# A change to a kernel

A Trainium2 kernel in raw Bass. Each change is traced through the code before it is run; then its result is given, and at the end why.

## The inputs

From the reference program:

~~~python
D_MODEL = 1024
BATCH = 1
SEQ = 512
DEPTH = 2
HEAD_DIM = 64
ATTN_HQ = 8
ATTN_HKV = 2
ATTN_GROUP = ATTN_HQ // ATTN_HKV
WINDOW = 128
ATTN_BLOCK = 128
ROT_DIM = HEAD_DIM // 4
ROPE_THETA = 500000.0
DN_H = 4
DN_DK = 64
DN_DV = 64
DN_CONV = 4
DN_CHUNK = 64
CV_GROUPS = 4
CV_C = CV_GROUPS * HEAD_DIM
CV_K = 31
ATTN_QW = ATTN_HQ * HEAD_DIM
ATTN_KVW = ATTN_HKV * HEAD_DIM
DN_KW = DN_H * DN_DK
DN_VW = DN_H * DN_DV
D_MIX = ATTN_QW + DN_VW + CV_C
IN_SIZES = (ATTN_QW, ATTN_KVW, ATTN_KVW, DN_KW, DN_KW, DN_VW, DN_H, DN_H, DN_VW, 2 * CV_C)
N_IN = ATTN_QW + 2 * ATTN_KVW + 2 * DN_KW + 2 * DN_VW + 2 * DN_H + 2 * CV_C
D_FF = 2816
N_EXPERTS = 8
TOP_K = 2
D_FF_EXPERT = 1024
N_DENSE = (DEPTH + 1) // 2
N_MOE = DEPTH // 2
EPS = 1e-6
kernel_name = 'hymba_style_swa_deltanet_conformer_moe_adaln'
~~~

The reference program's inputs, by name, type and shape:

~~~text
x: float32 [1, 512, 1024]
c: float32 [1, 1024]
positions: int32 [1, 512]
ada_w: float32 [2, 2, 1024, 3072]
ada_b: float32 [2, 2, 3072]
norm_mix_g: float32 [2, 1024]
norm_ffn_g: float32 [2, 1024]
w_in: float32 [2, 1024, 2312]
attn_sinks: float32 [2, 8]
dn_conv_w: float32 [2, 4, 768]
dn_a_log: float32 [2, 4]
dn_dt_bias: float32 [2, 4]
dn_norm_g: float32 [2, 64]
cv_dw_w: float32 [2, 31, 256]
cv_dw_b: float32 [2, 256]
cv_ln_g: float32 [2, 256]
cv_ln_b: float32 [2, 256]
w_out: float32 [2, 1024, 1024]
ffn_w_gate: float32 [1, 1024, 2816]
ffn_w_up: float32 [1, 1024, 2816]
ffn_w_down: float32 [1, 2816, 1024]
router_w: float32 [1, 1024, 8]
router_b: float32 [1, 8]
moe_w_gate: float32 [1, 8, 1024, 1024]
moe_w_up: float32 [1, 8, 1024, 1024]
moe_w_down: float32 [1, 8, 1024, 1024]
final_norm_g: float32 [1024]
~~~

## The kernel

This version passes the check below. Parts that the changes do not touch are left out, as marked.

~~~python
import numpy as np
import concourse.bass as bass
from concourse import mybir
from contextlib import ExitStack
F32 = mybir.dt.float32
F32R = mybir.dt.float32r
I32 = mybir.dt.int32
ALU = mybir.AluOpType
ACT = mybir.ActivationFunctionType
AX = mybir.AxisListType
P = 128
D = 1024
S = 512
DC = D // P
DEPTH = 2
HD = 64
HQ, HKV = 8, 2
ROT = HD // 4
DN_CONV, DN_CHUNK = 4, 64
NCH = S // DN_CHUNK
NU = 2 * NCH
CV_K = 31
D_FF = 2816
FC = D_FF // P
NE = 8
FE = 1024 // P
N_IN_TILES = 18
EPS = 1e-6
NEG = -1.0e30
Q0, K0, V0, DQ, DK, DV, DZ, CA, CB = 0, 4, 5, 6, 8, 10, 12, 14, 16
C_COLS = {}
# ... lines 32 to 38 left out
N_CONST = _at
P_COLS = {}
# ... lines 41 to 47 left out
N_PAR = _at
T_IN = [0, 70 + 16]
T_OUT = [18, 70 + 16 + 18]
T_GU0 = 26
T_DN0 = 70
T_MOE = 70 + 16 + 26
T_END = T_MOE + NE * 24
KD = FC // 2
U_IN = [1, 1 + 9 + 4 + 22 + 4]
U_OUT = [1 + 9, U_IN[1] + 9]
U_GU0 = U_OUT[0] + 4
U_DN0 = U_GU0 + 22
U_MOE = U_OUT[1] + 4
X_USES = [1, U_GU0, U_IN[1], U_MOE, U_MOE + NE * 12]
def constants():
    c = np.zeros((P, N_CONST), np.float32)
    def put(name, a):
        lo, hi = C_COLS[name]
        c[:a.shape[0], lo:hi] = a.reshape(a.shape[0], hi - lo)
# ... lines 67 to 83 left out
    lev = np.zeros((P, 6, P))
# ... lines 85 to 90 left out
    put("reset", np.tile((np.arange(S) % 64 != 0) * 1.0, (P, 1)))
# ... lines 92 to 105 left out
    put("rank", np.tile(8.0 - np.arange(8), (P, 1)))
    return c
def trunk(nc, xT, consts, params, pos, ada, w8, w11, outT):
    ctx = ExitStack()
    with ctx:
        def sb(name, shape, dt=F32, stack=ctx):
            return stack.enter_context(nc.sbuf_tensor(name, [P] + shape, dt))
        sems = {}
        def sem(name):
            if name not in sems:
                sems[name] = ctx.enter_context(nc.semaphore(name))
            return sems[name]
# ... lines 118 to 122 left out
        raw = sb("raw", [2, KD * P])
        whi = sb("whi", [2, KD * P], F32R)
        wlo = sb("wlo", [2, KD * P], F32R)
        mod = sb("mod", [96])
        sclg = sb("sclg", [4, DC])
        small = sb("small", [256])
        cosb = sb("cosb", [S])
        sinb = sb("sinb", [S])
        rstd = sb("rstd", [S])
        with ExitStack() as room:
            scr = sb("scr", [17 * 1024], stack=room)
            proj = sb("proj", [N_IN_TILES, S], stack=room)
        with ExitStack() as room:
            adar = sb("adar", [4, DC * 256], stack=room)
            posi = sb("posi", [S], I32, stack=room)
            ang = sb("ang", [4, S], stack=room)
            cact = sb("cact", [2 * DC], stack=room)
        with ExitStack() as room:
            ghi = sb("ghi", [FC, S], F32R, stack=room)
            glo = sb("glo", [FC, S], F32R, stack=room)
            sg = sb("sg", [S], stack=room)
            gt = sb("gt", [S], stack=room)
        with ExitStack() as room:
            sb("experts_hidden", [FE, S], stack=room)
            comb = sb("comb", [NE, S], stack=room)
            combt = sb("combt", [S], stack=room)
            combm = sb("combm", [S], stack=room)
            logit = sb("logit", [4 * NE * 8], stack=room)
        h = scr[:, 0:DC * S].rearrange("p (c s) -> p c s", c=DC)
        ps = ctx.enter_context(nc.psum_tensor("ps", [P, 8, 512], F32))
        def C(name, rows=P):
            lo, hi = C_COLS[name]
            return cst[0:rows, lo:hi]
        def PR(name, n=0, w=1, rows=P):
            lo, _ = P_COLS[name]
            return par[0:rows, lo + n:lo + n + w]
        def unit(n, w=1):
            return scr[:, n * 1024:(n + w) * 1024]
        def cmp(ap):
            return ap.rearrange("p (u j) -> p u j", u=NU)
        def bdv(ap):
            return ap.rearrange("p (u a j) -> p u a j", u=NU, a=2)
        def lhs(ap, u):
            return ap[:, u * P:(u + 1) * P]
        def two(b):
            return ps[:, b:b + 2, :].rearrange("p b (u j) -> p (b u) j", j=64)
        def over2(ap):
            return ap.unsqueeze(2).broadcast_to([P, NU, 2, 64])
        def mask4(m):
            return m.rearrange("p (a j) -> p a j", a=2).unsqueeze(1).broadcast_to([P, NU, 2, 64])
        def col(ap16):
            return ap16.unsqueeze(2).broadcast_to([P, NU, 64])
        QA, KA, VA, GCJ, BJ, ET, LT, AT, VB = (unit(n) for n in (0, 1, 2, 3, 4, 5, 6, 7, 8))
        KBD, VBD, KBG, KG = unit(9, 2), unit(11, 2), unit(13, 2), unit(15, 2)
        TT, TC = unit(3), unit(4)
        MT, TTBD, XBD = unit(9, 2), unit(11, 2), unit(1, 2)
        UC, WBD = unit(5), unit(13, 2)
        ST, STBD = unit(3)[:, 0:128], unit(3)[:, 256:512]
        VN, VNBD = unit(4)[:, 0:128], unit(4)[:, 256:512]
        gcI, bI, egl, t16, sI, kgI = (small[:, n * 16:n * 16 + 16] for n in range(6))
        mx, negm, esk, den, rden, rsum = (small[:, 96 + n * 8:104 + n * 8] for n in range(6))
        SM = unit(0, 2).rearrange("p (h k) -> p h k", h=8)
        EX = unit(2, 2).rearrange("p (h k) -> p h k", h=8)
        PT = unit(4).rearrange("p (c k q) -> p c k q", c=4, k=2)
        VTOK = unit(5)[:, 0:512].rearrange("p (n d) -> p n d", n=4)
        ROTT = unit(6, 3)[:, 0:5 * S].rearrange("p (c s) -> p c s", c=5)
        BA = unit(14)[0:8, 0:512]
        BROW = unit(14)[0:8, 512:1024]
        GROW = unit(15)[0:8, 0:512]
        GTMP = unit(15)[0:8, 512:1024]
        block = ctx.enter_context(nc.Block())
        @block.sync
        def _(sp):
            sp.dma_start(cst[:], consts).then_inc(sem("inputs_in"), 16)
            sp.dma_start(par[:], params).then_inc(sem("inputs_in"), 16)
            sp.dma_start(x[:], xT.rearrange("(c p) s -> p c s", p=P)).then_inc(sem("inputs_in"), 16)
            sp.dma_start(posi[:], pos.partition_broadcast(P)).then_inc(sem("inputs_in"), 16)
            def load_ada(i, j, first=False):
                if not first:
                    sp.wait_ge(sem("ada_used"), 4 * i + j - 3)
                sp.dma_start(adar[:, j, :], ada[bass.ds(4 * i + j, 1), :, :].rearrange("a p n -> p (a n)"))\
                    .then_inc(sem(f"ada_in{j}"), 16)
            for j in range(4):
                load_ada(0, j, True)
            with sp.Fori(1, 12) as i:
                for j in range(4):
                    load_ada(i, j)
            def load_tile(src, n, slot, g, width):
                sp.wait_ge(sem("lo_ready"), g - 1)
                sp.dma_start(raw[:, slot, 0:width], src[bass.ds(n, 1), :, :].rearrange("a p n -> p (a n)"))\
                    .then_inc(sem(f"tile_in{slot}"), 16)
            for j in range(2):
                sp.dma_start(raw[:, j, 0:DC * P], w8[j, :, :]).then_inc(sem(f"tile_in{j}"), 16)
            with sp.Fori(1, T_DN0 // 2) as i:
                for j in range(2):
                    load_tile(w8, 2 * i + j, j, 2 * i + j, DC * P)
            with sp.Fori(0, 8) as i:
                for j in range(2):
                    load_tile(w11, 2 * i + j, j, 2 * i + j + T_DN0, KD * P)
            with sp.Fori(0, (T_END + 2 - T_DN0 - 16) // 2) as i:
                for j in range(2):
                    load_tile(w8, 2 * i + j + T_DN0, j, 2 * i + j + T_DN0 + 16, DC * P)
            sp.wait_ge(sem("out_ready"), DC)
            sp.dma_start(outT.rearrange("(c p) s -> p c s", p=P), h).then_inc(sem("stored"), 16)
            sp.wait_ge(sem("stored"), 16)
        @block.gpsimd
        def _(pool):
            for name in ("bank_free0", "bank_free1", "glo_ready"):
                pool.sem_inc(sem(name), 1)
        @block.tensor
        def _(pe):
            pe.wait_ge(sem("inputs_in"), 64)
            pe.wait_ge(sem("cact_ready"), 1)
            def ada_group(i, j):
                for m in range(2):
                    for k in range(DC):
                        ins = pe.matmul(ps[:, 7, bass.ds(8 * i + 2 * j + m, 1)],
                                        adar[:, j, k * 256 + m * P:k * 256 + m * P + P],
                                        cact[:, k:k + 1], start=(k == 0), stop=(k == DC - 1))
                ins.then_inc(sem("ada_used"), 1)
            with pe.Fori(0, 12) as i:
                for j in range(4):
                    pe.wait_ge(sem(f"ada_in{j}"), 16 * i + 16)
                    ada_group(i, j)
            def squares(s):
                pe.wait_ge(sem("sq_ready"), s + 1)
                for k in range(DC):
                    ins = pe.matmul(ps[:, 2, :], C("ones"), h[:, k, :], start=(k == 0), stop=(k == DC - 1))
                ins.then_inc(sem("ssum_ready"), 1)
            def tile(g, slot, b, rhs_hi, rhs_lo, k0, kn, start, stop):
                pe.wait_ge(sem("lo_ready"), g + 1)
                n = 0
                for k in range(kn):
                    w_hi = whi[:, slot, k * P:(k + 1) * P]
                    w_lo = wlo[:, slot, k * P:(k + 1) * P]
                    for a, r in ((w_hi, rhs_hi), (w_hi, rhs_lo), (w_lo, rhs_hi)):
                        ins = pe.matmul(ps[:, b, :], a, r[:, k0 + k, :], start=(start and n == 0),
                                        stop=(stop and n == 3 * kn - 1))
                        n += 1
                ins.then_inc(sem("tile_done"), 1)
            def pairs(iters, g0, u0, rhs_hi, rhs_lo, base=0, ubase=0, hidden=None):
                with pe.Fori(0, iters) as i:
                    for j in range(2):
                        if hidden is not None and j == 0:
                            pe.wait_ge(sem("glo_ready"), hidden)
                        pe.wait_ge(sem(f"bank_free{j}"), u0 + ubase + i)
                        tile(g0 + base + 2 * i + j, j, j, rhs_hi, rhs_lo, 0, DC, True, True)
            def h_ready(s):
                pe.wait_ge(sem("h_ready"), 8 * s + 8)
            for layer in range(DEPTH):
# ... lines 273 to 331 left out
                for hp in range(2):
                    ins = pe.matmul(ps[:, hp, :], C("selg", 8)[:, hp * P:(hp + 1) * P], GROW, start=True, stop=True)
                ins.then_inc(sem("rows_spread"), 1)
                pe.wait_ge(sem("kv_bd_ready"), 2 * v)
                pe.wait_ge(sem("bj_ready"), v)
                pe.wait_ge(sem("gcj_ready"), 2 * v)
                for u in range(NU):
                    o = slice((u % 8) * 64, (u % 8) * 64 + 64)
                    c = slice(u * 64, u * 64 + 64)
                    pe.matmul(ps[:, u // 8, o], lhs(KBD, u), KA[:, c], start=True, stop=True)
                    pe.matmul(ps[:, 2 + u // 8, o], lhs(KBD, u), QA[:, c], start=True, stop=True)
                    pe.matmul(ps[:, 4 + u // 8, o], lhs(KBD, u), C("istk"), start=True, stop=True)
                    ins = pe.matmul(ps[:, 6 + u // 8, o], lhs(VBD, u), C("istk"), start=True, stop=True)
                ins.then_inc(sem("gram_done"), 1)
                for lv in range(1, 6):
                    m = 5 * layer + lv - 1
                    pe.wait_ge(sem("tt_ready"), 5 * layer + lv)
                    for u in range(NU):
                        ins = pe.matmul(ps[:, u // 8, (u % 8) * 64:(u % 8) * 64 + 64], lhs(TTBD, u), C("istk"),
                                        start=True, stop=True)
                    ins.then_inc(sem("t_done"), 1)
                    pe.wait_ge(sem("tc_ready"), m + 1)
                    pe.wait_ge(sem("mt_ready"), m + 1)
                    for u in range(NU):
                        ins = pe.matmul(ps[:, 2 + u // 8, (u % 8) * 64:(u % 8) * 64 + 64], lhs(MT, u),
                                        TC[:, u * 64:u * 64 + 64], start=True, stop=True)
                    ins.then_inc(sem("x_done"), 1)
                    pe.wait_ge(sem("xbd_ready"), m + 1)
                    for u in range(NU):
                        ins = pe.matmul(ps[:, 4 + u // 8, (u % 8) * 64:(u % 8) * 64 + 64], lhs(XBD, u),
                                        TT[:, u * 64:u * 64 + 64], start=True, stop=True)
                    ins.then_inc(sem("yt_done"), 1)
                pe.wait_ge(sem("tt_final"), v)
                for u in range(NU):
                    o = slice((u % 8) * 64, (u % 8) * 64 + 64)
                    c = slice(u * 64, u * 64 + 64)
                    pe.matmul(ps[:, u // 8, o], lhs(TTBD, u), VB[:, c], start=True, stop=True)
                    ins = pe.matmul(ps[:, 2 + u // 8, o], lhs(KBG, u), TT[:, c], start=True, stop=True)
                ins.then_inc(sem("uw_done"), 1)
                for n in range(NCH):
# ... lines 372 to 378 left out
                    for hp in range(2):
                        u = hp * 8 + n
                        ins = pe.matmul(ps[:, 5, hp * 64:hp * 64 + 64], lhs(KG, u), VN[:, hp * 64:hp * 64 + 64],
                                        start=True, stop=True)
                    ins.then_inc(sem("kv_done"), 1)
                    for hp in range(2):
                        u = hp * 8 + n
                        pe.matmul(ps[:, 6 + hp, n * 64:n * 64 + 64], STBD[:, hp * P:(hp + 1) * P], QA[:, u * 64:u * 64 + 64],
                                  start=True, stop=False)
                        ins = pe.matmul(ps[:, 6 + hp, n * 64:n * 64 + 64], VNBD[:, hp * P:(hp + 1) * P],
                                        AT[:, u * 64:u * 64 + 64], start=False, stop=True)
                    ins.then_inc(sem("o_done"), 1)
                pe.wait_ge(sem("osq_ready"), v)
                for hp in range(2):
                    ins = pe.matmul(ps[:, hp, :], C("bones"), unit(9)[:, hp * S:(hp + 1) * S], start=True, stop=True)
                ins.then_inc(sem("oss_done"), 1)
                pe.wait_ge(sem("cv_ready"), v)
                for n in range(2):
                    ins = pe.matmul(ps[:, 2, :], C("ones"), proj[:, 6 + n, :], start=(n == 0), stop=(n == 1))
                ins.then_inc(sem("cmean_done"), 1)
                pe.wait_ge(sem("csq_ready"), v)
                for n in range(2):
                    ins = pe.matmul(ps[:, 3, :], C("ones"), proj[:, CB + n, :], start=(n == 0), stop=(n == 1))
                ins.then_inc(sem("cvar_done"), 1)
                pe.wait_ge(sem("ylo_ready"), v)
                pairs(4, T_OUT[layer], U_OUT[layer], hhi, hlo)
                squares(2 * layer + 1)
                h_ready(2 * layer + 1)
                if layer == 0:
                    pairs(FC, T_GU0, U_GU0, hhi, hlo)
                    pe.wait_ge(sem("glo_ready"), 1 + FC)
                    with pe.Fori(0, 4) as i:
                        for j in range(2):
                            pe.wait_ge(sem(f"bank_free{j}"), U_DN0 + i)
# ... lines 413 to 434 left out
        def _(act):
            count = {}
            def mark(ins, name, n=1):
                count[name] = count.get(name, 0) + n
                ins.then_inc(sem(name), 1)
                act.wait_ge(sem(name), count[name])
            def split(slot, g, use, width=DC * P):
                act.wait_ge(sem(f"tile_in{slot}"), use)
                if not (isinstance(g, int) and g < 2):
                    act.wait_ge(sem("tile_done"), g - 1)
                act.activation(whi[:, slot, 0:width], raw[:, slot, 0:width], ACT.Copy).then_inc(sem("hi_ready"), 1)
            def use_of(g_half):
                return 16 * g_half + 16
            def norm(s):
# ... lines 449 to 456 left out
                for k in range(DC):
                    act.wait_ge(sem("hn_ready"), 8 * s + k + 1)
                    mark(act.activation(h[:, k, :], h[:, k, :], ACT.Identity, scale=sclg[:, s, k:k + 1],
                                        bias=mod[:, s * 24 + k:s * 24 + k + 1]), "hs_ready")
                    act.activation(hhi[:, k, :], h[:, k, :], ACT.Copy).then_inc(sem("hhi_ready"), 1)
            act.wait_ge(sem("inputs_in"), 64)
            act.activation(cact[:, 0:DC], PR("c", 0, DC), ACT.Silu).then_inc(sem("cact_ready"), 1)
            act.wait_ge(sem("ang_ready"), 2)
            act.activation(sinb[:], ang[:, 2, :], ACT.Sin).then_inc(sem("sincos"), 1)
# ... lines 466 to 469 left out
            for layer in range(DEPTH):
# ... lines 471 to 481 left out
                for n in range(4):
# ... lines 483 to 493 left out
                    for a in range(2):
# ... lines 495 to 497 left out
                        act.activation(PT[:, :, lo // P:2, :],
                                       ps[:, 4:6, :].rearrange("p b (c k q) -> p (b c) k q", c=2, k=2)[:, :, lo // P:2, :],
                                       ACT.Copy).then_inc(sem("pt_ready"), 1)
                act.wait_ge(sem("dconv_done"), v)
                mark(act.activation(unit(0, 3), unit(0, 3), ACT.Silu), "dsilu_ready")
                mark(act.activation(proj[:, DZ:DZ + 2, :], proj[:, DZ:DZ + 2, :], ACT.Silu), "zsilu_ready")
                act.activation(proj[:, CB:CB + 2, :], proj[:, CB:CB + 2, :], ACT.Sigmoid).then_inc(sem("csig_ready"), 1)
                act.activation(unit(9, 2), unit(0, 2), ACT.Square).then_inc(sem("dn_sq_ready"), 1)
                act.wait_ge(sem("rows_in"), v)
# ... lines 507 to 514 left out
                act.activation(GTMP, GTMP, ACT.Ln, bias=1.0).then_inc(sem("g_ln"), 1)
                act.activation(small[0:8, 200:201], PR("alog", layer, 1, 8), ACT.Exp).then_inc(sem("g_ln"), 1)
                act.wait_ge(sem("rows_spread"), v)
                act.activation(BJ, ps[:, 6:8, :].rearrange("p b n -> p (b n)"), ACT.Copy).then_inc(sem("bj_ready"), 1)
                act.wait_ge(sem("dift_ready"), v)
                act.activation(ET, ET, ACT.Exp).then_inc(sem("et_ready"), 1)
                act.wait_ge(sem("gci_ready"), v)
                act.activation(t16, gcI, ACT.Exp).then_inc(sem("egi_ready"), 1)
                act.activation(egl, cmp(GCJ)[:, :, 63], ACT.Exp).then_inc(sem("egi_ready"), 1)
                act.activation(kgI, kgI, ACT.Exp).then_inc(sem("egi_ready"), 1)
                act.wait_ge(sem("gram_done"), v)
                act.wait_ge(sem("gram_read"), v)
                act.activation(KA, GCJ, ACT.Exp).then_inc(sem("egj_ready"), 1)
                for lv in range(1, 6):
                    act.wait_ge(sem("t_done"), 5 * layer + lv)
                    act.wait_ge(sem("tt_ready"), 5 * layer + lv)
                    act.activation(TC, ps[:, 0:2, :].rearrange("p b n -> p (b n)"), ACT.Copy).then_inc(sem("tc_ready"), 1)
                act.wait_ge(sem("uw_done"), v)
                act.activation(UC, ps[:, 0:2, :].rearrange("p b n -> p (b n)"), ACT.Copy).then_inc(sem("uc_ready"), 1)
                act.wait_ge(sem("o_done"), NCH * v)
                act.activation(unit(9), ps[:, 6:8, :].rearrange("p b n -> p (b n)"), ACT.Square).then_inc(sem("osq_ready"), 1)
                act.wait_ge(sem("oss_done"), v)
                act.activation(unit(10), ps[:, 0:2, :].rearrange("p b n -> p (b n)"), ACT.Sqrt, scale=1.0 / 64,
                               bias=C("eps")).then_inc(sem("orms_ready"), 1)
                act.wait_ge(sem("cxc_ready"), v)
                act.activation(proj[:, CB:CB + 2, :], proj[:, 6:8, :], ACT.Square).then_inc(sem("csq_ready"), 1)
                act.wait_ge(sem("cvar_done"), v)
                act.activation(rstd[:], ps[:, 3, :], ACT.Sqrt, scale=1.0 / 256, bias=C("eps")).then_inc(sem("crms_ready"), 1)
                act.wait_ge(sem("cn_ready"), v)
                for n in range(2):
                    mark(act.activation(proj[:, 6 + n, :], proj[:, 6 + n, :], ACT.Silu,
                                        scale=PR("lng", layer * 2 + n), bias=PR("lnb", layer * 2 + n)), "cy_ready")
                act.wait_ge(sem("yd_ready"), v)
                act.activation(hhi[:], proj[:, 0:8, :], ACT.Copy).then_inc(sem("yhi_ready"), 1)
                g0 = T_OUT[layer]
                with act.Fori(0, 4) as i:
# ... lines 551 to 553 left out
                def gate_up(g0, k0, u0, off=0, uoff=0):
                    def step(i, j, width):
                        split(j, g0 + off + 2 * i + j + 2, 16 * i + 8 * (g0 + off) + 32, width)
                    def one(i, width):
                        step(i, 0, width)
                        act.wait_ge(sem("tile_done"), g0 + off + 2 * i + 1)
                        act.wait_ge(sem("bank_free1"), u0 + uoff + i)
                        act.activation(sg[:], ps[:, 0, :], ACT.Silu).then_inc(sem("bank_free0"), 1)
                        step(i, 1, width)
                        if layer == 0:
                            act.wait_ge(sem("bank_free1"), u0 + uoff + i + 1)
                        else:
                            act.wait_ge(sem("gt_ready"), k0 - FC + i + 1)
                        act.activation(ghi[:, bass.ds(i, 1), :], gt[:].unsqueeze(1), ACT.Copy).then_inc(sem("ghi_ready"), 1)
                    return one
                if layer == 0:
# ... lines 570 to 591 left out
        def _(dve):
            count = {}
            here = [0]
            def link(ins):
                here[0] += 1
                ins.then_inc(sem("dve_step"), 1)
                dve.wait_ge(sem("dve_step"), here[0])
            def mark(ins, name):
                count[name] = count.get(name, 0) + 1
                ins.then_inc(sem(name), 1)
                dve.wait_ge(sem(name), count[name])
            def tt(out, a, b, op=ALU.mult):
                return dve.tensor_tensor(out, a, b, op)
            def stt(out, a, s, b, op0=ALU.mult, op1=ALU.add):
                return dve.scalar_tensor_tensor(out=out, in0=a, scalar=s, in1=b, op0=op0, op1=op1)
            def split(slot, g, width=DC * P):
                dve.wait_ge(sem("hi_ready"), g + 1)
                dve.tensor_tensor(wlo[:, slot, 0:width], raw[:, slot, 0:width], whi[:, slot, 0:width].bitcast(F32),
                                  ALU.subtract).then_inc(sem("lo_ready"), 1)
            def norm(s):
                dve.wait_ge(sem("rms_ready"), s + 1)
                link(dve.reciprocal(rstd[:], rstd[:]))
                if s == 4:
                    for k in range(DC):
                        stt(h[:, k, :], x[:, k, :], PR("fg", k), rstd[:], ALU.mult, ALU.mult).then_inc(sem("out_ready"), 1)
                    return
                for k in range(DC):
                    tt(h[:, k, :], x[:, k, :], rstd[:]).then_inc(sem("hn_ready"), 1)
                for k in range(DC):
                    dve.wait_ge(sem("hhi_ready"), 8 * s + k + 1)
                    tt(hlo[:, k, :], h[:, k, :], hhi[:, k, :].bitcast(F32), ALU.subtract).then_inc(sem("h_ready"), 1)
            dve.wait_ge(sem("inputs_in"), 64)
            two_pi = 2 * np.pi
# ... lines 625 to 631 left out
            for n, shift in ((2, 0.0), (3, 0.25)):
                link(dve.tensor_scalar(ang[:, 1, :], ang[:, 0, :], float(1 / two_pi), shift, ALU.mult, ALU.add))
                link(dve.tensor_scalar(ang[:, 1, :], ang[:, 1, :], magic, None, ALU.add))
                link(dve.tensor_scalar(ang[:, 1, :], ang[:, 1, :], magic, None, ALU.subtract))
                prev = ang[:, 0, :]
                for cc in (c1, c2, c3, c4):
                    link(stt(ang[:, n, :], ang[:, 1, :], -cc, prev))
                    prev = ang[:, n, :]
                link(dve.tensor_scalar(ang[:, n, :], ang[:, n, :], float(two_pi * shift), float(np.float32(3.1415925)),
                                       ALU.add, ALU.min))
                dve.tensor_scalar(ang[:, n, :], ang[:, n, :], -float(np.float32(3.1415925)), None, ALU.max)\
                    .then_inc(sem("ang_ready"), 1)
            dve.wait_ge(sem("sincos"), 2)
            link(dve.tensor_scalar(cosb[:], cosb[:], C("rotm"), C("nrotm"), ALU.mult, ALU.add))
            link(dve.tensor_scalar(sinb[:], sinb[:], C("rotm"), None, ALU.mult))
            for g in range(2):
                split(g, g)
            dve.wait_ge(sem("ada_used"), 48)
            mark(tt(mod[:], ps[:, 7, 0:96], PR("adab", 0, 96), ALU.add), "mod_ready")
            mark(stt(sclg[:], mod[:].rearrange("p (s t k) -> p s t k", s=4, t=3)[:, :, 1, :], 1.0,
                     PR("ng", 0, 4 * DC).rearrange("p (s k) -> p s k", s=4), ALU.add, ALU.mult), "mod_ready")
            for layer in range(DEPTH):
                v = layer + 1
                norm(2 * layer)
                g0 = T_IN[layer]
                with dve.Fori(0, 9) as i:
                    for j in range(2):
                        split(j, g0 + 2 * i + j + 2)
                dve.wait_ge(sem("ba_done"), v)
                dve.tensor_copy(BA, ps[0:8, 3, :]).then_inc(sem("ba_copied"), 1)
                dve.wait_ge(sem("rot_done"), v)
                bc = lambda ap: ap.unsqueeze(1).broadcast_to([P, 5, S])
                link(tt(ROTT, ps[:, 2:7, :], bc(sinb[:])))
                link(tt(proj[:, 0:5, :], proj[:, 0:5, :], bc(cosb[:])))
                tt(proj[:, 0:5, :], proj[:, 0:5, :], ROTT, ALU.add).then_inc(sem("rope_done"), 1)
                dve.wait_ge(sem("vt_done"), v)
                dve.tensor_copy(VTOK, ps[:, 7, :].rearrange("p (n d) -> p n d", n=4)).then_inc(sem("vtok_ready"), 1)
# ... lines 669 to 690 left out
                for n in range(6):
                    o = unit(0, 3)[:, n * S:(n + 1) * S]
                    src = proj[:, DQ + n, :]
                    w = lambda k: PR("dconv", (layer * 6 + n) * 4 + k)
                    link(dve.tensor_scalar(o, src, w(3), None, ALU.mult))
                    for k in (2, 1, 0):
                        d = 3 - k
                        if (n, k) == (5, 0):
                            stt(o[:, d:], src[:, :S - d], w(k), o[:, d:]).then_inc(sem("dconv_done"), 1)
                        else:
                            link(stt(o[:, d:], src[:, :S - d], w(k), o[:, d:]))
                dve.wait_ge(sem("ba_copied"), v)
                mark(dve.tensor_scalar(GROW, BA, PR("dtb", layer, 1, 8), None, ALU.add), "rows_in")
                dve.wait_ge(sem("csig_ready"), v)
                link(tt(proj[:, CA:CA + 2, :], proj[:, CA:CA + 2, :], proj[:, CB:CB + 2, :]))
                dve.wait_ge(sem("g_ln"), 2 * v)
                link(dve.tensor_scalar(GROW, GROW, 0.0, None, ALU.max))
                link(tt(GROW, GROW, GTMP, ALU.add))
                mark(dve.tensor_scalar(small[0:8, 201:202], small[0:8, 200:201], -1.0, None, ALU.mult), "alog_neg")
                dve.tensor_scalar(GROW, GROW, small[0:8, 201:202], None, ALU.mult).then_inc(sem("gate_rows"), 1)
                dve.wait_ge(sem("dn_norm_ready"), v)
                link(dve.reciprocal(unit(11, 2), unit(11, 2)))
                link(tt(unit(0, 2), unit(0, 2), unit(11, 2)))
                mark(tt(bdv(KBD), over2(cmp(KA)), mask4(C("bd"))), "kv_bd_ready")
                mark(tt(bdv(VBD), over2(cmp(VA)), mask4(C("bd"))), "kv_bd_ready")
                dve.wait_ge(sem("rows_spread"), v)
                for hp in range(2):
                    mark(dve.tensor_tensor_scan(GCJ[:, hp * S:(hp + 1) * S], C("reset"), ps[:, hp, :], 0.0,
                                                ALU.mult, ALU.add), "gcj_ready")
                dve.wait_ge(sem("bj_ready"), v)
                istk = C("istk").unsqueeze(1).broadcast_to([P, NU, 64])
                link(tt(cmp(LT), cmp(GCJ), istk))
                mark(dve.tensor_reduce(gcI, cmp(LT), AX.X, ALU.add), "gci_tmp")
# ... lines 724 to 731 left out
                dve.wait_ge(sem("et_ready"), v)
                link(tt(cmp(LT), two(0), cmp(ET)))
                link(tt(LT, LT, BJ))
                link(tt(cmp(AT), two(2), cmp(ET)))
                link(tt(cmp(ET), two(4), col(sI)))
                link(tt(bdv(KBG), over2(cmp(ET)), mask4(C("bd"))))
                link(tt(cmp(ET), two(4), col(kgI)))
                link(tt(bdv(KG), over2(cmp(ET)), mask4(C("bd"))))
                mark(tt(cmp(VB), two(6), col(bI)), "gram_read")
                dve.wait_ge(sem("egj_ready"), v)
                link(tt(QA, QA, KA))
                lev = lambda n: C("lev")[:, n * P:(n + 1) * P]
                link(tt(bdv(TTBD), over2(cmp(LT)), mask4(lev(0))))
                link(tt(bdv(TTBD), mask4(C("ident")), bdv(TTBD), ALU.subtract))
                link(tt(cmp(TT), cmp(LT), C("lev1c").unsqueeze(1).broadcast_to([P, NU, 64])))
                mark(tt(cmp(TT), istk, cmp(TT), ALU.subtract), "tt_ready")
                for lv in range(1, 6):
                    m = 5 * layer + lv
                    mark(tt(bdv(MT), over2(cmp(LT)), mask4(lev(lv))), "mt_ready")
                    dve.wait_ge(sem("x_done"), m)
                    mark(tt(bdv(XBD), over2(two(2)), mask4(C("bd"))), "xbd_ready")
                    dve.wait_ge(sem("yt_done"), m)
                    link(tt(cmp(TT), cmp(TT), two(4), ALU.subtract))
                    mark(tt(bdv(TTBD), over2(cmp(TT)), mask4(C("bd"))), "tt_ready" if lv < 5 else "tt_final")
                dve.wait_ge(sem("uw_done"), v)
                link(tt(bdv(WBD), over2(two(2)), mask4(C("bd"))))
                dve.wait_ge(sem("uc_ready"), v)
                link(dve.memset(ST, 0.0))
                mark(dve.memset(STBD, 0.0), "state_ready")
                pr2 = lambda ap: ap.rearrange("p (a j) -> p a j", a=2)
                pr4 = lambda ap: ap.rearrange("p (u a j) -> p u a j", u=2, a=2)
                bd2 = C("bd").rearrange("p (a j) -> p a j", a=2).unsqueeze(1).broadcast_to([P, 2, 2, 64])
                uc3 = UC.rearrange("p (u n j) -> p u n j", u=2, n=NCH)
                for n in range(NCH):
                    m = NCH * layer + n
                    dve.wait_ge(sem("ws_done"), m + 1)
                    if m:
                        dve.wait_ge(sem("o_done"), m)
                    link(tt(pr2(VN), uc3[:, :, n, :], ps[:, 4, 0:128].rearrange("p (a j) -> p a j", a=2), ALU.subtract))
                    mark(tt(pr4(VNBD), pr2(VN).unsqueeze(2).broadcast_to([P, 2, 2, 64]), bd2), "vnew_ready")
                    dve.wait_ge(sem("kv_done"), m + 1)
                    dve.wait_ge(sem("o_done"), m + 1)
                    for hp in range(2):
                        o = ST[:, hp * 64:hp * 64 + 64]
                        link(stt(o, o, egl[:, hp * 8 + n:hp * 8 + n + 1], ps[:, 5, hp * 64:hp * 64 + 64]))
                    mark(tt(pr4(STBD), pr2(ST).unsqueeze(2).broadcast_to([P, 2, 2, 64]), bd2), "state_ready")
                dve.wait_ge(sem("orms_ready"), v)
                link(dve.reciprocal(unit(10), unit(10)))
                dve.wait_ge(sem("osq_ready"), v)
                yd = proj[:, 4:6, :]
                link(tt(yd, ps[:, 6:8, :], unit(10).rearrange("p (a s) -> p a s", a=2)))
                dve.wait_ge(sem("zsilu_ready"), v)
                mark(stt(yd, yd, PR("dng", layer), proj[:, DZ:DZ + 2, :], ALU.mult, ALU.mult), "yd_ready")
                for n in range(2):
                    o = proj[:, 6 + n, :]
                    src = proj[:, CA + n, :]
                    w = lambda k: PR("cconv", (layer * 2 + n) * CV_K + k)
                    link(dve.tensor_scalar(o, src, w(CV_K - 1), PR("cb", layer * 2 + n), ALU.mult, ALU.add))
                    for d in range(1, CV_K):
                        ins = stt(o[:, d:], src[:, :S - d], w(CV_K - 1 - d), o[:, d:])
                        if (n, d) == (1, CV_K - 1):
                            mark(ins, "cv_ready")
                        else:
                            link(ins)
                dve.wait_ge(sem("cmean_done"), v)
                cy = proj[:, 6:8, :]
                mark(stt(cy, ps[:, 2:3, :].broadcast_to([P, 2, S]), -1.0 / 256, cy), "cxc_ready")
                dve.wait_ge(sem("crms_ready"), v)
                link(dve.reciprocal(rstd[:], rstd[:]))
                mark(tt(cy, cy, rstd[:].unsqueeze(1).broadcast_to([P, 2, S])), "cn_ready")
                dve.wait_ge(sem("yhi_ready"), v)
                mark(tt(hlo[:], proj[:, 0:8, :], hhi[:].bitcast(F32), ALU.subtract), "ylo_ready")
                def residual(n, j, done, gate, uses):
                    dve.wait_ge(sem("tile_done"), done)
                    dve.wait_ge(sem(f"bank_free{j}"), uses)
                    stt(x[:, bass.ds(n, 1), :], ps[:, j:j + 1, :], mod[:, bass.ds(n + gate, 1)], x[:, bass.ds(n, 1), :])\
                        .then_inc(sem(f"bank_free{j}"), 1)
                g0 = T_OUT[layer]
                with dve.Fori(0, 4) as i:
                    for j in range(2):
                        split(j, g0 + 2 * i + j + 2)
# ... lines 813 to 815 left out
                norm(2 * layer + 1)
                def gate_up(i, g0, k0, u0, width, e=None):
                    for j in range(2):
                        split(j, g0 + 2 * i + j + 2, width)
# ... lines 820 to 824 left out
                    else:
                        tt(gt[:].unsqueeze(1), ps[:, 1:2, :], sg[:].unsqueeze(1)).then_inc(sem("bank_free1"), 1)
                        dve.wait_ge(sem("bank_free1"), u0 + i + 1)
                        tt(gt[:].unsqueeze(1), gt[:].unsqueeze(1), comb[:, bass.ds(e, 1), :]).then_inc(sem("gt_ready"), 1)
                    dve.wait_ge(sem("ghi_ready"), k0 + i + 1)
                    tt(glo[:, bass.ds(i, 1), :], gt[:].unsqueeze(1), ghi[:, bass.ds(i, 1), :].bitcast(F32), ALU.subtract)\
# ... lines 831 to 836 left out
                    def down(i, widths):
                        for j in range(2):
                            for half in range(2):
                                split(half, T_DN0 + 4 * i + 2 * j + half + 2, widths[j])
                            residual(2 * i + j, j, T_DN0 + 4 * i + 2 * j + 2, 24 + 16, U_DN0 + i)
# ... lines 842 to 848 left out
                    def slot(n):
                        return logit[:, n * 32:(n + 1) * 32].rearrange("p (t e) -> p t e", t=4)
                    def four(n):
                        return small[:, 204 + 4 * n:208 + 4 * n]
                    def wide(ap):
                        return ap.unsqueeze(2).broadcast_to([P, 4, NE])
# ... lines 855 to 876 left out
                        mark(dve.tensor_scalar(combm[0:NE, :], combt[0:NE, :], C("ident", NE)[:, e:e + 1], None, ALU.mult),
                             "combm_ready")
# ... lines 879 to 891 left out
def _chunks(a):
    return a.reshape((-1, P) + a.shape[1:]).swapaxes(0, 1)
def _tiles(w):
    k, n = w.shape
    return w.reshape(k // P, P, n // P, P).transpose(2, 1, 0, 3).reshape(n // P, P, k)
def kernel(**inputs):
# ... lines 898 to 905 left out
    for layer in range(DEPTH):
# ... lines 907 to 916 left out
    w8 = np.concatenate(tiles)
# ... lines 918 to 921 left out
    def put(name, v):
        lo, hi = P_COLS[name]
        params[:v.shape[0], lo:hi] = v.reshape(v.shape[0], hi - lo)
# ... lines 925 to 934 left out
    put("dng", np.tile(a["dn_norm_g"].T, (2, 1)))
# ... lines 936 to 946 left out
    args = [nc.dram_tensor(f"in_{k}", v.shape, mybir.dt.from_np(v.dtype), kind="ExternalInput").ap()
            for k, v in arrays.items()]
    out = nc.dram_tensor("out_T", (D, S), F32, kind="ExternalOutput").ap()
# ... lines 950 to 953 left out
~~~

## The check

Each version is built for the chip and then run in the instruction-level simulator with its race detector on. The run must end, and the outputs must be finite and agree with the reference within bounds. A version can fail by a data race, a semaphore race, a deadlock, NaN or inf, wrong values, a read of memory that it has not written, or a refusal by the build. The simulator fills memory that was never written with NaN and refuses most reads of bytes that still belong to an earlier tile. The race detector takes semaphore waits and drains, with what follows from them, as order. Queue order serves between TensorE's matmuls and transposes, except in the row-tile case below; on another engine it does not order a compute instruction's write after an earlier compute instruction's read, whatever the distance. It also counts as data races, when nothing orders them, two engines on one PSUM bank and 32-partition quadrant, reads included; two matmuls from different row tiles of one tiling mode into one bank and quadrant; and two Pool instructions in which different Q7 cores both read or both write the same 16 partitions, the cores being counted from each operand's start partition. A wait on an engine's compute instruction covers its earlier compute instructions. Most reads of SBUF or PSUM bytes last written under another tensor's name are refused, padding included.

## Change 1, to the kernel above

~~~diff
--- before.py
+++ after.py
@@ -136,7 +136,8 @@
             adar = sb("adar", [4, DC * 256], stack=room)
             posi = sb("posi", [S], I32, stack=room)
             ang = sb("ang", [4, S], stack=room)
-            cact = sb("cact", [2 * DC], stack=room)
+            cact = sb("cact", [DC], stack=room)
+            adac = sb("adac", [4, 256], stack=room)
         with ExitStack() as room:
             ghi = sb("ghi", [FC, S], F32R, stack=room)
             glo = sb("glo", [FC, S], F32R, stack=room)
@@ -199,7 +200,7 @@
             sp.dma_start(posi[:], pos.partition_broadcast(P)).then_inc(sem("inputs_in"), 16)
             def load_ada(i, j, first=False):
                 if not first:
-                    sp.wait_ge(sem("ada_used"), 4 * i + j - 3)
+                    sp.wait_ge(sem("ada_acc"), 4 * i + j - 3)
                 sp.dma_start(adar[:, j, :], ada[bass.ds(4 * i + j, 1), :, :].rearrange("a p n -> p (a n)"))\
                     .then_inc(sem(f"ada_in{j}"), 16)
             for j in range(4):
@@ -232,18 +233,13 @@
         @block.tensor
         def _(pe):
             pe.wait_ge(sem("inputs_in"), 64)
-            pe.wait_ge(sem("cact_ready"), 1)
-            def ada_group(i, j):
-                for m in range(2):
-                    for k in range(DC):
-                        ins = pe.matmul(ps[:, 7, bass.ds(8 * i + 2 * j + m, 1)],
-                                        adar[:, j, k * 256 + m * P:k * 256 + m * P + P],
-                                        cact[:, k:k + 1], start=(k == 0), stop=(k == DC - 1))
-                ins.then_inc(sem("ada_used"), 1)
             with pe.Fori(0, 12) as i:
                 for j in range(4):
-                    pe.wait_ge(sem(f"ada_in{j}"), 16 * i + 16)
-                    ada_group(i, j)
+                    pe.wait_ge(sem("ada_acc"), 4 * i + j + 1)
+                    for m in range(2):
+                        ins = pe.matmul(ps[:, 7, bass.ds(8 * i + 2 * j + m, 1)], adac[:, j, m * P:m * P + P],
+                                        C("ones")[:, 0:1], start=True, stop=True)
+                    ins.then_inc(sem("ada_used"), 1)
             def squares(s):
                 pe.wait_ge(sem("sq_ready"), s + 1)
                 for k in range(DC):
@@ -345,12 +341,7 @@
                 ins.then_inc(sem("gram_done"), 1)
                 for lv in range(1, 6):
                     m = 5 * layer + lv - 1
-                    pe.wait_ge(sem("tt_ready"), 5 * layer + lv)
-                    for u in range(NU):
-                        ins = pe.matmul(ps[:, u // 8, (u % 8) * 64:(u % 8) * 64 + 64], lhs(TTBD, u), C("istk"),
-                                        start=True, stop=True)
-                    ins.then_inc(sem("t_done"), 1)
-                    pe.wait_ge(sem("tc_ready"), m + 1)
+                    pe.wait_ge(sem("t_ready"), m + 1)
                     pe.wait_ge(sem("mt_ready"), m + 1)
                     for u in range(NU):
                         ins = pe.matmul(ps[:, 2 + u // 8, (u % 8) * 64:(u % 8) * 64 + 64], lhs(MT, u),
@@ -392,7 +383,8 @@
                 for hp in range(2):
                     ins = pe.matmul(ps[:, hp, :], C("bones"), unit(9)[:, hp * S:(hp + 1) * S], start=True, stop=True)
                 ins.then_inc(sem("oss_done"), 1)
-                pe.wait_ge(sem("cv_ready"), v)
+                for n in range(2):
+                    pe.wait_ge(sem(f"tap{n}"), CV_K * v)
                 for n in range(2):
                     ins = pe.matmul(ps[:, 2, :], C("ones"), proj[:, 6 + n, :], start=(n == 0), stop=(n == 1))
                 ins.then_inc(sem("cmean_done"), 1)
@@ -525,10 +517,6 @@
                 act.wait_ge(sem("gram_done"), v)
                 act.wait_ge(sem("gram_read"), v)
                 act.activation(KA, GCJ, ACT.Exp).then_inc(sem("egj_ready"), 1)
-                for lv in range(1, 6):
-                    act.wait_ge(sem("t_done"), 5 * layer + lv)
-                    act.wait_ge(sem("tt_ready"), 5 * layer + lv)
-                    act.activation(TC, ps[:, 0:2, :].rearrange("p b n -> p (b n)"), ACT.Copy).then_inc(sem("tc_ready"), 1)
                 act.wait_ge(sem("uw_done"), v)
                 act.activation(UC, ps[:, 0:2, :].rearrange("p b n -> p (b n)"), ACT.Copy).then_inc(sem("uc_ready"), 1)
                 act.wait_ge(sem("o_done"), NCH * v)
@@ -646,6 +634,26 @@
             link(dve.tensor_scalar(sinb[:], sinb[:], C("rotm"), None, ALU.mult))
             for g in range(2):
                 split(g, g)
+            dve.wait_ge(sem("cact_ready"), 1)
+            def ada_groups(i, pair, first):
+                for j in pair:
+                    dve.wait_ge(sem(f"ada_in{j}"), 16 * i + 16)
+                    if not first:
+                        dve.wait_ge(sem("ada_used"), 4 * i + j - 3)
+                for k in range(DC):
+                    for j in pair:
+                        w = adar[:, j, k * 256:(k + 1) * 256]
+                        if k == 0:
+                            ins = dve.tensor_scalar(adac[:, j, :], w, cact[:, 0:1], None, ALU.mult)
+                        else:
+                            dve.wait_ge(sem(f"ada_step{j}"), 7 * i + k)
+                            ins = stt(adac[:, j, :], w, cact[:, k:k + 1], adac[:, j, :])
+                        ins.then_inc(sem("ada_acc") if k == DC - 1 else sem(f"ada_step{j}"), 1)
+            for pair in ((0, 1), (2, 3)):
+                ada_groups(0, pair, True)
+            with dve.Fori(1, 12) as i:
+                for pair in ((0, 1), (2, 3)):
+                    ada_groups(i, pair, False)
             dve.wait_ge(sem("ada_used"), 48)
             mark(tt(mod[:], ps[:, 7, 0:96], PR("adab", 0, 96), ALU.add), "mod_ready")
             mark(stt(sclg[:], mod[:].rearrange("p (s t k) -> p s t k", s=4, t=3)[:, :, 1, :], 1.0,
@@ -703,6 +711,19 @@
                 mark(dve.tensor_scalar(GROW, BA, PR("dtb", layer, 1, 8), None, ALU.add), "rows_in")
                 dve.wait_ge(sem("csig_ready"), v)
                 link(tt(proj[:, CA:CA + 2, :], proj[:, CA:CA + 2, :], proj[:, CB:CB + 2, :]))
+                tap_list = [(d, n) for d in range(CV_K) for n in range(2)]
+                def taps(m):
+                    for _ in range(min(m, len(tap_list))):
+                        d, n = tap_list.pop(0)
+                        o = proj[:, 6 + n, :]
+                        src = proj[:, CA + n, :]
+                        w = PR("cconv", (layer * 2 + n) * CV_K + CV_K - 1 - d)
+                        if d == 0:
+                            ins = dve.tensor_scalar(o, src, w, PR("cb", layer * 2 + n), ALU.mult, ALU.add)
+                        else:
+                            dve.wait_ge(sem(f"tap{n}"), CV_K * layer + d)
+                            ins = stt(o[:, d:], src[:, :S - d], w, o[:, d:])
+                        ins.then_inc(sem(f"tap{n}"), 1)
                 dve.wait_ge(sem("g_ln"), 2 * v)
                 link(dve.tensor_scalar(GROW, GROW, 0.0, None, ALU.max))
                 link(tt(GROW, GROW, GTMP, ALU.add))
@@ -741,18 +762,24 @@
                 dve.wait_ge(sem("egj_ready"), v)
                 link(tt(QA, QA, KA))
                 lev = lambda n: C("lev")[:, n * P:(n + 1) * P]
-                link(tt(bdv(TTBD), over2(cmp(LT)), mask4(lev(0))))
-                link(tt(bdv(TTBD), mask4(C("ident")), bdv(TTBD), ALU.subtract))
                 link(tt(cmp(TT), cmp(LT), C("lev1c").unsqueeze(1).broadcast_to([P, NU, 64])))
-                mark(tt(cmp(TT), istk, cmp(TT), ALU.subtract), "tt_ready")
+                link(tt(cmp(TT), istk, cmp(TT), ALU.subtract))
+                mark(dve.transpose(TC, TT), "t_ready")
+                mark(tt(bdv(MT), over2(cmp(LT)), mask4(lev(1))), "mt_ready")
                 for lv in range(1, 6):
                     m = 5 * layer + lv
-                    mark(tt(bdv(MT), over2(cmp(LT)), mask4(lev(lv))), "mt_ready")
+                    taps(6)
                     dve.wait_ge(sem("x_done"), m)
                     mark(tt(bdv(XBD), over2(two(2)), mask4(C("bd"))), "xbd_ready")
+                    if lv < 5:
+                        mark(tt(bdv(MT), over2(cmp(LT)), mask4(lev(lv + 1))), "mt_ready")
+                    taps(6)
                     dve.wait_ge(sem("yt_done"), m)
                     link(tt(cmp(TT), cmp(TT), two(4), ALU.subtract))
-                    mark(tt(bdv(TTBD), over2(cmp(TT)), mask4(C("bd"))), "tt_ready" if lv < 5 else "tt_final")
+                    if lv < 5:
+                        mark(dve.transpose(TC, TT), "t_ready")
+                mark(tt(bdv(TTBD), over2(cmp(TT)), mask4(C("bd"))), "tt_final")
+                taps(2 * CV_K)
                 dve.wait_ge(sem("uw_done"), v)
                 link(tt(bdv(WBD), over2(two(2)), mask4(C("bd"))))
                 dve.wait_ge(sem("uc_ready"), v)
@@ -782,19 +809,10 @@
                 link(tt(yd, ps[:, 6:8, :], unit(10).rearrange("p (a s) -> p a s", a=2)))
                 dve.wait_ge(sem("zsilu_ready"), v)
                 mark(stt(yd, yd, PR("dng", layer), proj[:, DZ:DZ + 2, :], ALU.mult, ALU.mult), "yd_ready")
-                for n in range(2):
-                    o = proj[:, 6 + n, :]
-                    src = proj[:, CA + n, :]
-                    w = lambda k: PR("cconv", (layer * 2 + n) * CV_K + k)
-                    link(dve.tensor_scalar(o, src, w(CV_K - 1), PR("cb", layer * 2 + n), ALU.mult, ALU.add))
-                    for d in range(1, CV_K):
-                        ins = stt(o[:, d:], src[:, :S - d], w(CV_K - 1 - d), o[:, d:])
-                        if (n, d) == (1, CV_K - 1):
-                            mark(ins, "cv_ready")
-                        else:
-                            link(ins)
                 dve.wait_ge(sem("cmean_done"), v)
                 cy = proj[:, 6:8, :]
+                for n in range(2):
+                    dve.wait_ge(sem(f"tap{n}"), CV_K * v)
                 mark(stt(cy, ps[:, 2:3, :].broadcast_to([P, 2, S]), -1.0 / 256, cy), "cxc_ready")
                 dve.wait_ge(sem("crms_ready"), v)
                 link(dve.reciprocal(rstd[:], rstd[:]))
~~~

### Trace

1. Hunks in order.
 - Allocation: `cact` goes from 16 to 8 columns; new `adac` [4, 256] in the same room.
 - SP `load_ada`: waits on `ada_acc` instead of `ada_used`.
 - PE ada: 16 matmuls per group become two, `adac` against a column of `ones`, into PSUM bank 7.
 - PE levels: the TTBD transposes go; `t_ready` replaces `tt_ready`/`tc_ready`.
 - PE conv: waits on `tap0` and `tap1` instead of `cv_ready`.
 - ACT: the TC copies go.
 - DVE start: `ada_groups`, placed after the two `split` calls; new `ada_step{j}` and `ada_acc`.
 - DVE conv: `taps` over `proj[:, 6 + n]`.
 - DVE levels: `dve.transpose(TC, TT)`, MT written one level early, TTBD once at the end.
 - DVE tail: the old conv loop goes; tap waits come before `cxc_ready`.

2. Allocation. `adac` adds 4 KiB to a room of about 42 KiB, which shares its bytes with `scr` plus `proj` (68 + 36 KiB). The room's peak is set elsewhere. `adac` is written by DVE at k = 0 before any read. `cact` is written in columns 0 to 7 by `act.activation(cact[:, 0:DC], ...)`, and only k = 0..7 are read. Space and names hold.

3. Ada counts. For i = 0, k = 0..6 increment `ada_step{j}`, so k waits for `7 * 0 + k`, which is exactly k. For i = 1, k = 1 waits for 8: seven from before plus one. For i = 11, k = 7 waits for 84: 77 plus 7. `ada_acc` rises once per group, in the order j = 0, 1, 2, 3, so group (i, j) gives 4i + j + 1, the value PE waits for. DVE overwrites `adac[:, j]` after `ada_used` reaches 4i + j - 3, the PE read of the previous trip. The arithmetic is consistent.

4. Ada values. Each column sum over partitions of `adac` times 1.0 equals the old chain, if `ones` holds 1.0. Its fill is in left-out lines, but `scale=1.0 / 256` and `-1.0 / 256` on its sums fit 1.0. The matmul operands are SBUF and the output is one column of bank 7. DVE reads bank 7 only after `ada_used` 48.

5. Who lets the ada loads advance, given where the new DVE code stands? SP issues `load_ada(0, j, True)` for j = 0..3 without waiting. Then `with sp.Fori(1, 12)` begins with i = 1, j = 0: `sp.wait_ge(sem("ada_acc"), 4 * i + j - 3)`, that is `ada_acc >= 1`. Only after all twelve trips does SP's program reach `sp.dma_start(raw[:, j, 0:DC * P], w8[j, :, :]).then_inc(sem(f"tile_in{j}"), 16)`.

6. What must DVE pass before its first `ada_acc`? Its program runs the angle work, then `for g in range(2): split(g, g)`, then `dve.wait_ge(sem("cact_ready"), 1)` and `ada_groups`. The first `split(0, 0)` opens with `dve.wait_ge(sem("hi_ready"), g + 1)`, that is `hi_ready >= 1`. `hi_ready` is raised by ACT's `split`, which first does `act.wait_ge(sem(f"tile_in{slot}"), use)`. `tile_in0` is raised only by SP's raw-tile DMAs, and those stand behind the ada loop.

7. Could something else raise one of these? The Pool block increments only `bank_free0`, `bank_free1` and `glo_ready`. The SP block is printed in full, and no raw load precedes the ada loop. `ada_acc` is incremented only inside `ada_groups` at `k == DC - 1`. ACT's call of `split` for the first tiles is in left-out lines, but the printed body of `split` makes every call wait on a tile load, and any positive `use` is unmet.

8. The first trip, run by hand. SP: four ada DMAs, so `ada_in0..3` = 16, then blocked with `ada_acc` = 0. ACT: the Silu gives `cact_ready` = 1, later it blocks on `tile_in0` = 0. DVE: the angle work finishes, then it blocks on `hi_ready` = 0. PE: blocked on `ada_acc >= 1`. SP needs DVE, DVE needs ACT, ACT needs SP. Before the change SP's ada loop waited on `ada_used`, which PE raised from `ada_in` and `cact` alone, so the cycle was not there; moving the products onto DVE behind the splits makes it. No schedule avoids it, since each engine's waits stand in its own program order.

9. Level loop. VectorE transposes 32×32 blocks only, as the Trainium skill's VectorE page says. T before level lv appears to be block diagonal with blocks of 2^lv, at most 32 at lv = 5, and the final T is not transposed (`if lv < 5`). Under that reading, which rests on left-out level masks, the transpose within blocks equals the 64×64 one. `t_ready` and `mt_ready` both get five increments a layer: one before the loop and four inside. PE waits for m + 1, 1..5 and then 6..10. MT for lv + 1 is written after `x_done`, so PE has finished reading MT. TC is rewritten after `yt_done`, which follows its reads.

10. Other moved storage there: unit 4 (`BJ`) becomes TC after the linked `LT * BJ`; unit 3 becomes TT after `egj_ready`. `UC` still follows `uw_done`, behind `tt_final`. Banks 0 and 1 are free of the old transposes. Nothing fails in these lines.

11. Taps. The ten `taps(6)` calls make 60 and the last call takes the remaining 2 of 62. Tap d waits for `31 * layer + d`, which is the d earlier taps of that n plus the earlier layer. The destination `proj[:, 6 + n]` was last read by the linked dconv operations. PE waits for 31·v on both semaphores, and `cxc_ready` is guarded by `cmean_done`. These counts also close.

12. Weighing. The later parts look ordered, but none of them is reached. The certain fault comes first: SP waits for `ada_acc >= 1`, DVE waits for `hi_ready >= 1` before producing it, and ACT waits for a raw tile that SP issues later. The forecast is a deadlock at the start of the run.

Verdict before the run: it deadlocks (chance of passing: 3 in 100).

### Result

The version deadlocked.

~~~text
DeadlockException: Deadlock detected!
simulate(): machine quiescent with 19 timeline(s) still parked — deadlock:
  core 0 I-2187: parked on SemWait { wait: SyncWait { sync_type: semaphore, id: 106, ant_name: Some("tile_in0"), wait_mode: sem_ge_imm, wait_value: Some(16), wait_reg: None }, receive_overhead_ns: 8 }
  core 0 I-2946: parked on SemWait { wait: SyncWait { sync_type: semaphore, id: 169, ant_name: Some("hi_ready"), wait_mode: sem_ge_imm, wait_value: Some(1), wait_reg: None }, receive_overhead_ns: 7 }
[cut]
~~~

## Why change 1 failed

Another version passed the same check. Against the failing version:

~~~diff
--- before.py
+++ after.py
@@ -205,6 +205,8 @@
                     .then_inc(sem(f"ada_in{j}"), 16)
             for j in range(4):
                 load_ada(0, j, True)
+            for j in range(2):
+                sp.dma_start(raw[:, j, 0:DC * P], w8[j, :, :]).then_inc(sem(f"tile_in{j}"), 16)
             with sp.Fori(1, 12) as i:
                 for j in range(4):
                     load_ada(i, j)
@@ -212,8 +214,6 @@
                 sp.wait_ge(sem("lo_ready"), g - 1)
                 sp.dma_start(raw[:, slot, 0:width], src[bass.ds(n, 1), :, :].rearrange("a p n -> p (a n)"))\
                     .then_inc(sem(f"tile_in{slot}"), 16)
-            for j in range(2):
-                sp.dma_start(raw[:, j, 0:DC * P], w8[j, :, :]).then_inc(sem(f"tile_in{j}"), 16)
             with sp.Fori(1, T_DN0 // 2) as i:
                 for j in range(2):
                     load_tile(w8, 2 * i + j, j, 2 * i + j, DC * P)
~~~

The fault is a three-engine cycle of semaphore waits. SP issues four ada loads, then in `load_ada` waits `sp.wait_ge(sem("ada_acc"), 4 * i + j - 3)`, which is `ada_acc >= 1` at i = 1, j = 0. Only DVE raises `ada_acc`, in `ada_groups`, and that code stands after `split(g, g)`, whose first wait is `hi_ready >= 1`. ACT raises `hi_ready` in its own `split` after waiting for `tile_in0`. SP raises `tile_in0` by raw-tile DMAs that stood after the ada loop. The message shows two links: one timeline parked on `tile_in0` with `wait_value: Some(16)`, one on `hi_ready` with `Some(1)`; the SP link is cut off and follows from the code.

In the passing kernel SP waited on `ada_used`, which PE raised from `ada_in` and `cact` without any split, so the loop finished.

The repair puts the two `raw` loads before `with sp.Fori(1, 12)` and deletes them after it. Both loads are then issued before the first ada wait, so ACT and DVE proceed. This cures the cycle. The rule comes from the code: each engine runs its own stream in order.

A chip would hang too (not run): the Trainium skill's page on debugging hangs names an unsatisfiable set of semaphore waits as a cause.

The trace in hindsight. Steps 5 to 8 decided it: `ada_acc >= 1`, then `hi_ready >= 1`, then `tile_in0`, back to SP. One count in step 5 is false: `sp.Fori(1, 12)` makes eleven trips, i = 1 to 11, not twelve; the twelfth set of loads is the one issued before the loop, and the cycle does not depend on the count. Recounted: `ada_step` 84 = 7 · 11 + 7, taps 60 + 2 = 62, `t_ready` five per layer. The value 16 in the message settles step 7's doubt about the left-out ACT call: its wait is positive and parks on `tile_in0`. Step 4 rested on the unseen fill of `ones` and step 9 on unseen level masks; this run reached neither. The passing version keeps those lines and agrees with the reference, which settles both for the simulator. No second fault was named.

To carry over. When work that frees a load buffer moves to another engine, list the waits that stand before it in that engine's program and check that none depends on a DMA which the loading queue issues only after its own wait for that work.
